# A change to a kernel

A Trainium2 kernel in raw Bass. Each change is traced through the code before it is run; then its result is given, and at the end why.

## The inputs

From the reference program:

~~~python
D_MODEL = 1024
BATCH = 1
SEQ = 256
DEPTH = 2
GRID_W = 64
CTX_LEN = 256
N_MOD = 6
EPS = 1e-6
N_EVEN = (DEPTH + 1) // 2
N_ODD = DEPTH // 2
MLA_HEADS = 8
MLA_NOPE = 64
MLA_ROPE = 32
MLA_V = 64
MLA_Q_RANK = 256
MLA_KV_RANK = 128
MLA_SCALE = (MLA_NOPE + MLA_ROPE) ** -0.5
CONV_CH = 512
CONV_WIDTH = 31
AB_IN = MLA_Q_RANK + MLA_KV_RANK + MLA_ROPE + 2 * CONV_CH
AB_MIX = MLA_HEADS * MLA_V + CONV_CH
ROPE_BASE = 10000.0
Q_BLOCK = 128
HG_HEADS = 8
HG_DK = 128
HG_DV = D_MODEL // HG_HEADS
HG_F = HG_HEADS * HG_DK
HG_V = HG_HEADS * HG_DV
HG_IN = 3 * HG_F + 2 * HG_V
HG_CHUNK = 64
PEER_HEADS = 8
PEER_NKEYS = 128
PEER_EXPERTS = PEER_NKEYS * PEER_NKEYS
PEER_QDIM = 256
PEER_HALF = PEER_QDIM // 2
PEER_TOPK = 16
PEER_BLOCK = 128
kernel_name = 'hybrid_mla_conformer_hgrn2_peer_block'
_drawn_inputs = setup_inputs
def setup_inputs(seed: int = 0) -> dict:
    key = jax.random.key(seed)
    ks = iter(jax.random.split(key, 32))
    def nrm(shape, scale):
        return jax.random.normal(next(ks), shape, jnp.float32) * scale
    def gain(shape):
        return 1.0 + nrm(shape, 0.02)
    d = D_MODEL
    return {
        'x': nrm((BATCH, SEQ, d), 1.0),
        'c': nrm((BATCH, d), 1.0),
        'ctx': nrm((BATCH, CTX_LEN, d), 1.0),
        'c_ctx': nrm((d,), 1.0),
        'ada_w': nrm((DEPTH, d, N_MOD * d), 0.5 * d ** -0.5),
        'ada_b': nrm((DEPTH, N_MOD * d), 0.02),
        'norm1_g': gain((DEPTH, d)),
        'norm2_g': gain((DEPTH, d)),
        'ab_w_in': nrm((N_EVEN, d, AB_IN), d ** -0.5),
        'mla_q_norm_g': gain((N_EVEN, MLA_Q_RANK)),
        'mla_w_uq': nrm((N_EVEN, MLA_Q_RANK, MLA_HEADS * (MLA_NOPE + MLA_ROPE)), MLA_Q_RANK ** -0.5),
        'mla_kv_norm_g': gain((N_EVEN, MLA_KV_RANK)),
        'mla_w_ukv': nrm((N_EVEN, MLA_KV_RANK, MLA_HEADS * (MLA_NOPE + MLA_V)), MLA_KV_RANK ** -0.5),
        'conv_w': nrm((N_EVEN, CONV_WIDTH, CONV_CH), CONV_WIDTH ** -0.5),
        'conv_b': nrm((N_EVEN, CONV_CH), 0.02),
        'conv_ln_g': gain((N_EVEN, CONV_CH)),
        'conv_ln_b': nrm((N_EVEN, CONV_CH), 0.02),
        'ab_w_out': nrm((N_EVEN, AB_MIX, d), AB_MIX ** -0.5),
        'hg_w_in': nrm((N_ODD, d, HG_IN), d ** -0.5),
        'hg_lower_bound': nrm((DEPTH, 2, HG_F), 0.1),
        'hg_norm_g': gain((N_ODD, HG_V)),
        'hg_w_out': nrm((N_ODD, HG_V, d), HG_V ** -0.5),
        'peer_w_q': nrm((DEPTH, d, PEER_HEADS * PEER_QDIM), d ** -0.5),
        'peer_sub_keys': nrm((DEPTH, PEER_HEADS, 2, PEER_NKEYS, PEER_HALF), PEER_HALF ** -0.5),
        'peer_u': nrm((DEPTH, PEER_EXPERTS, d), d ** -0.5),
        'peer_v': nrm((DEPTH, PEER_EXPERTS, d), 0.25),
        'final_norm_g': gain((d,)),
    }
def setup_inputs(seed=0):
    import zlib
    import numpy as np
    out = dict(_drawn_inputs(seed))
    spreads = {}
    factors = {'ctx': 3.041,
     'norm1_g': 5.707,
     'norm2_g': 6.083,
     'mla_q_norm_g': 8.0,
     'mla_kv_norm_g': 8.0,
     'conv_b': 8.0,
     'conv_ln_g': 8.0,
     'conv_ln_b': 8.0,
     'hg_lower_bound': 3.781,
     'hg_norm_g': 8.0,
     'final_norm_g': 2.8}
    for name, (base, spread) in spreads.items():
        noise = np.random.default_rng([zlib.crc32(name.encode()), seed]).standard_normal(out[name].shape)
        drawn = base * np.exp(spread * noise) if base else spread * noise
        out[name] = __import__('jax').numpy.asarray(drawn.astype(out[name].dtype))
    for name, factor in factors.items():
        out[name] = (out[name] * factor).astype(out[name].dtype)
    return out
~~~

## The kernel

This version passes the check below. Parts that the changes do not touch are left out, as marked.

~~~python
import concourse.bass as bass
from concourse import mybir
from contextlib import ExitStack
FP32 = mybir.dt.float32
U32 = mybir.dt.uint32
ALU = mybir.AluOpType
ACT = mybir.ActivationFunctionType
AX = mybir.AxisListType.X
P = 128
D = 1024
KT = D // P
T = 256
N2 = 2 * T
EPS = 1e-6
MOD_TILES = 6 * KT
HEADS = 8
NOPE, ROPE, VDIM = 64, 32, 64
QK = NOPE + ROPE
MLA_SCALE = QK ** -0.5
CONV_T = 4
TAPS = 31
HALO = TAPS // 2
CHUNK = 64
TOPK = 16
RING = 4
# ... lines 26 to 31 stand in the diff
        self.eng, self.sem, self.base, self.n = eng, sem, base, 0
    def __call__(self, ins):
        self.n += 1
        ins.then_inc(self.sem, 1)
        self.eng.wait_ge(self.sem, self.base + self.n)
def build(nc, t, out):
    with ExitStack() as whole:
        def sem(name):
            return whole.enter_context(nc.semaphore(name))
        def sb(name, shape, dt=FP32, ctx=whole):
            return ctx.enter_context(nc.sbuf_tensor(name, shape, dt))
        def ps(name, shape, ctx):
            return ctx.enter_context(nc.psum_tensor(name, shape, FP32))
        xT = sb("xT", [P, KT, N2])
        cst = sb("cst", [P, C_END])
        ones = sb("ones", [P, P])
        vecs = sb("vecs", [P, 128])
        modT = sb("modT", [P, 2, 6, KT, 2])
        gainT = sb("gainT", [P, 2, 2, KT, 2])
        wring = sb("wring", [P, RING, KT * P])
        ident = cst[:, C_ID:C_ID + P]
        V_N1, V_N2, V_FIN, V_QG, V_KVG, V_CB, V_LNG, V_LNB, V_HGN = 0, 16, 32, 40, 42, 43, 47, 51, 55
# ... lines 54 to 61 stand in the diff
            first[name] = g
            g += n
        def load_tile(sp, name, i, g):
            if g >= RING:
                sp.wait_ge(acc_ready, g - (RING - 1))
            sp.dma_start(wring[:, g % RING, :], t[name][i]).then_inc(w_loaded[g % RING], 16)
        def lin_ahead(sp, which):
            if which + 1 < len(lin):
                name, n = lin[which]
                for j in range(RING):
                    load_tile(sp, lin[which + 1][0], j, first[name] + n + j)
        def lin_loads(sp, which):
            name, n = lin[which]
            for i in range(RING, n):
                load_tile(sp, name, i, first[name] + i)
            lin_ahead(sp, which)
        def lin_matmuls(pe, which, psum, rhs, n_cols, after=None):
            name, n = lin[which]
            g0 = first[name]
            for i in range(n):
                j = i % RING
                pe.wait_ge(w_loaded[j], 16 * ((g0 + i) // RING + 1))
                pe.wait_ge(acc_free, g0 + i + 1)
                for k in range(KT):
                    last = nc.tensor.matmul(psum[:, j, 0:n_cols], wring[:, j, k * P:(k + 1) * P],
                                            rhs(k), start=(k == 0), stop=(k == KT - 1))
                last.then_inc(acc_ready, 1)
                if after:
                    after(i)
        def lin_evac(eng, which, one):
            name, n = lin[which]
            g0 = first[name]
            for i in range(n):
                eng.wait_ge(acc_ready, g0 + i + 1)
                one(i, i % RING).then_inc(acc_free, 1)
        def lin_done(eng, which, tiles=None):
            name, n = lin[which]
            eng.wait_ge(acc_free, RING + first[name] + (tiles or n))
        s_xT, s_const, s_cond, s_sc, s_mod = sem("s_xT"), sem("s_const"), sem("s_cond"), sem("s_sc"), sem("s_mod")
        a_loaded = [sem(f"a_loaded{j}") for j in range(RING)]
        a_ready, a_copied, a_turned = sem("a_ready"), sem("a_copied"), sem("a_turned")
        GROUPS = 6 * D // 512
        FIRST = RING
        assert FIRST * 512 == 2 * D
        cond = ExitStack()
        scT = sb("scT", [P, KT, 2], ctx=cond)
        adab = sb("adab", [P, 2, MOD_TILES], ctx=cond)
        def mod_finish(chain, l, parts, columns):
            n0, n = parts[0] * KT, len(parts) * KT
            chain(nc.vector.tensor_tensor(modT[:, l].rearrange("p m k c -> p (m k) c")[:, n0:n0 + n], columns,
                                          adab[:, l, n0:n0 + n].unsqueeze(2).broadcast_to([P, n, 2]), ALU.add))
            for w in range(2):
                if 3 * w + 1 in parts:
                    gain = vecs[:, (V_N1, V_N2)[w] + 8 * l:][:, 0:8].unsqueeze(2).broadcast_to([P, KT, 2])
                    chain(nc.vector.scalar_tensor_tensor(
                        out=gainT[:, l, w], in0=modT[:, l, 3 * w + 1], scalar=1.0, in1=gain,
                        op0=ALU.add, op1=ALU.mult))
        def first_modulation(aw):
            with ExitStack() as c:
                rows = sb("rows", [P, FIRST, 512], ctx=c)
                pm = ps("pm", [P, FIRST, 512], c)
                pt = ps("pt", [P, 4 * FIRST, 2], c)
                block = c.enter_context(nc.Block())
                @block.sync
                def _(sp):
                    sp.dma_start(scT[:], t["cT"]).then_inc(s_cond, 16)
                    sp.dma_start(aw[:, 0, :], t["ada_w"][0]).then_inc(a_loaded[0], 16)
                    sp.dma_start(cst[:], t["consts"]).then_inc(s_const, 16)
                    sp.dma_start(vecs[:, 0:63], t["vecs"]).then_inc(s_const, 16)
                    sp.dma_start(adab[:].rearrange("p l n -> p (l n)"), t["ada_b"]).then_inc(s_const, 16)
                    for j in range(1, FIRST):
                        sp.dma_start(aw[:, j, :], t["ada_w"][j]).then_inc(a_loaded[j], 16)
                    sp.dma_start(xT[:], t["xT"]).then_inc(s_xT, 16)
                    for j in range(RING):
                        load_tile(sp, lin[0][0], j, j)
                    for j in range(FIRST):
                        sp.wait_ge(a_ready, j + 1)
                        sp.dma_start(aw[:, j, :], t["ada_w"][FIRST + j]).then_inc(a_loaded[j], 16)
                    sp.wait_ge(s_xT, 16)
                @block.gpsimd
# ... lines 142 to 144 left out
                def _(act):
                    act.wait_ge(s_cond, 16)
                    nc.scalar.activation(scT[:], scT[:], ACT.Silu).then_inc(s_sc, 1)
                @block.tensor
                def _(pe):
# ... lines 150 to 155 left out
                    pe.wait_ge(s_sc, 1)
# ... lines 157 to 168 left out
                def _(dve):
                    chain = Chain(dve, s_mod)
                    chain(nc.vector.memset(rows[:], 0.0))
                    dve.sem_inc(acc_free, RING)
# ... lines 173 to 179 left out
        sq_ready, sum_ready, rs_ready, y_ready, root_ready = (sem(f"norm_{x}") for x in ("sq", "sum", "rs", "y", "root"))
        def norm_phase(tag, src, dst, cols, l, w, c0=0, scratch=None):
            n = norms["done"]
            norms["done"] += 1
            with ExitStack() as c:
                if scratch is None:
                    sq = sb(f"{tag}_sqb", [P, KT, cols], ctx=c)
                    rs = sb(f"{tag}_rsb", [P, cols], ctx=c)
# ... lines 188 to 191 left out
                def affine(eng, k):
                    for c2 in range(cols // T):
# ... lines 194 to 207 left out
                def _(act):
                    for k in range(KT):
                        nc.scalar.activation(sq[:, k], src[:, k, c0:c0 + cols], ACT.Square).then_inc(sq_ready, 1)
# ... lines 211 to 216 left out
                def _(pe):
                    for k in range(KT):
                        pe.wait_ge(sq_ready, KT * n + k + 1)
                        last = nc.tensor.matmul(pn[:, 0:cols], ones[:], sq[:, k], start=(k == 0), stop=(k == KT - 1))
                    last.then_inc(sum_ready, 1)
                @block.vector
                def _(dve):
                    dve.wait_ge(sum_ready, n + 1)
                    nc.vector.tensor_scalar(rs[:], pn[:, 0:cols], 1.0 / D, EPS, ALU.mult, ALU.add).then_inc(rs_ready, 1)
# ... lines 226 to 228 left out
                    for k in range(KT):
                        nc.vector.tensor_tensor(dst[:, k, 0:cols], src[:, k, c0:c0 + cols], rs[:], ALU.mult).then_inc(y_ready, 1)
# ... lines 231 to 235 left out
        def residual_evac(psum, cols, l, part):
            def one(i, j):
                for c2 in range(cols // T):
# ... lines 239 to 245 left out
        with ExitStack() as c0:
            mix = sb("mix", [P, KT, N2], ctx=c0)
            with ExitStack() as c1:
                cT = sb("cT", [P, 12, N2], ctx=c1)
                with ExitStack() as c:
                    hT = sb("hT0", [P, KT, N2], ctx=c)
                    aw = sb("aw", [P, RING, KT * 512], ctx=c)
                    first_modulation(aw)
                    norm_phase("n0", xT, hT, N2, 0, 0)
                    part = sb("mod_part", [P, RING, 2, 512], ctx=c)
                    pl = ps("pl0", [P, RING, 512], c)
                    pc = ps("pc0", [P, 4 * (GROUPS - FIRST), 2], c)
                    m_part, m_used, m_turned, m_fin = (sem(f"mod0_{x}") for x in ("part", "used", "turned", "fin"))
                    m_loaded = [sem(f"mod0_loaded{j}") for j in range(RING)]
# ... lines 260 to 265 left out
                    def _(pool):
                        for n, g in enumerate(later):
                            if n >= RING:
                                pool.wait_ge(m_used, n - RING + 1)
                                pool.dma_start(aw[:, n % RING, :], t["ada_w"][g]).then_inc(m_loaded[n % RING], 16)
                    @block.vector
                    def _(dve):
                        for n in range(len(later)):
                            if n < RING:
                                dve.wait_ge(a_loaded[n], 32)
                            else:
                                dve.wait_ge(m_loaded[n % RING], 16)
                            if n >= RING:
                                dve.wait_ge(m_turned, n - RING + 1)
                            for k in range(KT):
                                for x in range(2):
                                    w, to = aw[:, n % RING, k * 512:(k + 1) * 512], part[:, n % RING, x, :]
# ... lines 283 to 290 left out
                            dve.sem_inc(m_used, 1)
# ... lines 292 to 294 left out
                    def _(pe):
                        def turn(i):
                            n = i - 3
                            if 0 <= n < len(later):
                                pe.wait_ge(m_used, n + 1)
                                for q in range(4):
                                    for x in range(2):
                                        last = nc.tensor.matmul(pc[:, 4 * n + q, x:x + 1],
                                                                part[:, n % RING, x, q * P:(q + 1) * P],
                                                                ones[:, 0:1], start=True, stop=True)
                                last.then_inc(m_turned, 1)
                        lin_matmuls(pe, 0, pl, lambda k: hT[:, k, :], N2, after=turn)
                    @block.scalar
                    def _(act):
                        lin_evac(act, 0, lambda i, j: nc.scalar.copy(cT[:, i:i + 1, :], pl[:, j:j + 1, :]))
                mla_phase(nc, t, sem, sb, ps, cT, mix, cst, vecs, ones, ident,
                          (V_QG, V_KVG, V_CB, V_LNG, V_LNB), scT, mod_finish)
            with ExitStack() as c:
                pl = ps("pl1", [P, RING, 512], c)
# ... lines 314 to 324 left out
        uv_loaded = [sem(f"uv_loaded{j}") for j in range(SLOTS)]
        def peer_layer(l):
            which = {0: 2, 1: 6}[l]
            peer_phase(nc, t, sem, sb, ps, xT, modT, cst, ident, l, norm_phase, load_tile, lin_ahead, which,
                       first[lin[which][0]], w_loaded, wring, acc_ready, acc_free, uv_loaded)
        peer_layer(0)
        hgrn_phase(nc, t, sem, sb, ps, xT, modT, cst, vecs, ones, ident, norm_phase, lin_loads,
                   lin_matmuls, lin_evac, lin_done, residual_evac, V_HGN)
        peer_layer(1)
        s_out = sem("s_out")
# ... lines 335 to 342 left out
def mla_phase(nc, t, sem, sb, ps, cT, mix, cst, vecs, ones, ident, cols, scT, mod_finish):
    V_QG, V_KVG, V_CB, V_LNG, V_LNB = cols
    rope_rows = slice(NOPE, QK)
    with ExitStack() as c:
# ... lines 347 to 354 left out
        m1_loaded = [sem(f"m1_loaded{j}") for j in range(2)]
        m1_ready, m1_copied, m1_turned, m1_done = (sem(f"m1_{x}") for x in ("ready", "copied", "turned", "done"))
        s_w = sem("mla_w")
        s_act, s_pe, s_dve, s_pool = sem("mla_act"), sem("mla_pe"), sem("mla_dve"), sem("mla_pool")
        s_q, s_qe, s_k, s_ke, s_v = (sem(f"mla_{x}") for x in ("q", "qe", "k", "ke", "v"))
        with ExitStack() as c2:
# ... lines 361 to 369 left out
            pq = ps("mla_pq", [P, 3, 512], c2)
# ... lines 371 to 385 left out
            def _(act):
                nc.scalar.activation(lat[:], cT[:, 0:3, :], ACT.Square).then_inc(s_act, 1)
                nc.scalar.copy(KS[rope_rows, 0:T], cT[QK:P, 3, 0:T]).then_inc(s_act, 1)
                act.wait_ge(s_dve, 2)
                nc.scalar.activation(rs[:], rs[:], ACT.Sqrt).then_inc(s_act, 1)
                for h in range(HEADS):
                    act.wait_ge(s_q, h + 1)
                    nc.scalar.copy(Q[:, h, :], pq[0:QK, h % 3, :])
                    nc.scalar.copy(QS[rope_rows, h, :], pq[QK:P, h % 3, 0:T]).then_inc(s_qe, 1)
                for m in range(4):
                    act.wait_ge(s_v, m + 1)
                    nc.scalar.copy(V[:, m, :], pq[:, (HEADS + m) % 3, :]).then_inc(s_qe, 1)
            @block.tensor
            def _(pe):
# ... lines 400 to 405 left out
                for h in range(HEADS):
                    if h >= 3:
                        pe.wait_ge(s_qe, h - 2)
                    for k in range(2):
                        last = nc.tensor.matmul(pq[:, h % 3, :], wuq[:, k, h * P:(h + 1) * P], lat[:, k, :],
                                                start=(k == 0), stop=(k == 1))
                    last.then_inc(s_q, 1)
# ... lines 413 to 418 left out
                for m in range(4):
                    pe.wait_ge(s_qe, HEADS + m - 2)
                    nc.tensor.matmul(pq[:, (HEADS + m) % 3, :], lat[:, 2, m * P:(m + 1) * P], wuv[:],
                                     start=True, stop=True).then_inc(s_v, 1)
            @block.vector
            def _(dve):
# ... lines 425 to 442 left out
                def rope(h):
                    dve.wait_ge(s_qe, h + 1)
# ... lines 445 to 456 left out
        with ExitStack() as c2:
# ... lines 458 to 468 left out
            at = {x: sem(f"att_{x}") for x in ("s", "mx", "nmx", "exp", "t", "copied", "o", "rd", "norm", "sg", "gated", "conv")}
# ... lines 470 to 473 left out
            def keys(m):
# ... lines 475 to 481 left out
            def _(pe):
# ... lines 483 to 499 left out
                for u in range(len(units) + 2):
                    modulation(3 * u)
                    if u < len(units):
                        m, h = units[u]
                        lo, hi = keys(m)
# ... lines 505 to 509 left out
                    if 1 <= u <= len(units):
                        v = u - 1
                        lo, hi = keys(units[v][0])
# ... lines 513 to 519 left out
                    if u >= 2:
                        v = u - 2
                        m, h = units[v]
                        lo, hi = keys(m)
# ... lines 524 to 535 left out
            def _(act):
                nc.scalar.activation(sg[:].rearrange("p a b n -> p (a b n)"),
                                     cT[:, 8:12, :].rearrange("p a n -> p (a n)"), ACT.Sigmoid).then_inc(at["sg"], 1)
                for u in range(len(units) + 1):
                    if u < len(units):
                        lo, hi = keys(units[u][0])
# ... lines 542 to 548 left out
                    if u >= 1:
                        v = u - 1
                        lo, hi = keys(units[v][0])
# ... lines 552 to 554 left out
                        nc.scalar.copy(probT[:, v % 2, lo:hi, :], pT[:, v % 2, lo:hi, :]).then_inc(at["copied"], 1)
                    if u in copied_at:
# ... lines 557 to 560 left out
                        nc.scalar.copy(rows[0:2, g % 2, :], pm[0:2, g % 2, :]).then_inc(m1_copied, 1)
            @block.vector
            def _(dve):
# ... lines 564 to 569 left out
                for u in range(len(units) + 2):
                    if u < len(units):
                        lo, hi = keys(units[u][0])
# ... lines 573 to 584 left out
                                                        ALU.mult, ALU.add).then_inc(at["conv"], 1)
                            else:
                                dve.wait_ge(at["conv"], CONV_T * (u - 1) + i + 1)
                                nc.vector.scalar_tensor_tensor(out=conv[:, i], in0=src, scalar=w, in1=conv[:, i],
                                                               op0=ALU.mult, op1=ALU.add).then_inc(at["conv"], 1)
                    if u >= 2:
                        v = u - 2
                        m, h = units[v]
                        dve.wait_ge(at["exp"], v + 1)
                        nc.vector.reciprocal(rden[:, v % 2:v % 2 + 1], den[:, v % 2:v % 2 + 1]).then_inc(at["rd"], 1)
                        dve.wait_ge(at["o"], v + 1)
                        dve.wait_ge(at["rd"], v + 1)
                        nc.vector.tensor_scalar(O[:, m, h * VDIM:(h + 1) * VDIM], pO[:, v % 2, 0:VDIM],
                                                rden[:, v % 2:v % 2 + 1], None, ALU.mult).then_inc(at["norm"], 1)
                dve.wait_ge(m1_turned, GROUPS)
                mod_finish(Chain(dve, m1_done), 1, range(6), turned)
        with ExitStack() as c2:
            sq = sb("conv_sq", [P, CONV_T, N2], ctx=c2)
            rs = sb("conv_rs", [P, N2], ctx=c2)
            pOT = ps("pOT", [P, 4, 512], c2)
            pL = ps("pL", [P, 2, 512], c2)
            ot, ln_pe, ln_dve, ln_act = sem("ot"), sem("ln_pe"), sem("ln_dve"), sem("ln_act")
            cv = conv[:].rearrange("p c s n -> p c (s n)")
            block = c2.enter_context(nc.Block())
            @block.tensor
            def _(pe):
                for i in range(CONV_T):
                    last = nc.tensor.matmul(pL[:, 0], ones[:], cv[:, i], start=(i == 0), stop=(i == CONV_T - 1))
                last.then_inc(ln_pe, 1)
                for k in range(4):
                    for m in range(4):
                        last = nc.tensor.transpose(pOT[:, k, m * P:(m + 1) * P], O[:, m, k * P:(k + 1) * P], ident)
                    last.then_inc(ot, 1)
                for i in range(CONV_T):
                    pe.wait_ge(ln_act, i + 1)
                    last = nc.tensor.matmul(pL[:, 1], ones[:], sq[:, i], start=(i == 0), stop=(i == CONV_T - 1))
                last.then_inc(ln_pe, 1)
            @block.vector
            def _(dve):
                chain = Chain(dve, ln_dve)
                dve.wait_ge(ln_pe, 1)
                for i in range(CONV_T):
                    chain(nc.vector.scalar_tensor_tensor(out=cv[:, i], in0=pL[:, 0], scalar=-1.0 / 512,
                                                         in1=cv[:, i], op0=ALU.mult, op1=ALU.add))
                dve.wait_ge(ln_pe, 2)
                chain(nc.vector.tensor_scalar(rs[:], pL[:, 1], 1.0 / 512, EPS, ALU.mult, ALU.add))
                dve.wait_ge(ln_act, CONV_T + 1)
                chain(nc.vector.reciprocal(rs[:], rs[:]))
                for i in range(CONV_T):
                    chain(nc.vector.tensor_tensor(cv[:, i], cv[:, i], rs[:], ALU.mult))
                for k in range(4):
                    dve.wait_ge(ot, k + 1)
                    nc.vector.tensor_copy(mix[:, k, :], pOT[:, k, :])
            @block.scalar
            def _(act):
                for i in range(CONV_T):
                    act.wait_ge(ln_dve, i + 1)
                    nc.scalar.activation(sq[:, i], cv[:, i], ACT.Square).then_inc(ln_act, 1)
                act.wait_ge(ln_dve, CONV_T + 1)
                nc.scalar.activation(rs[:], rs[:], ACT.Sqrt).then_inc(ln_act, 1)
                for i in range(CONV_T):
                    act.wait_ge(ln_dve, CONV_T + 3 + i)
                    nc.scalar.activation(mix[:, 4 + i, :], cv[:, i], ACT.Silu, scale=vecs[:, V_LNG + i:V_LNG + i + 1],
                                         bias=vecs[:, V_LNB + i:V_LNB + i + 1])
def peer_phase(nc, t, sem, sb, ps, xT, modT, cst, ident, l, norm_phase, load_tile, lin_ahead, which, g0,
               w_loaded, wring, acc_ready, acc_free, uv_loaded):
    blocks = (4, 2)[l]
    cols = blocks * P
    steps = blocks * HEADS
    picks = steps * TOPK
    AHEAD = 2
    HEADS_AHEAD = 1 if blocks == 4 else 2
    SBUFS = HEADS_AHEAD
    LINKS = 24
    SCORES_READ, MAX_KNOWN = 9, 17
    def loads_before(j):
        return 0 if l == 0 else (4 * HEADS * TOPK - j + SLOTS - 1) // SLOTS
    with ExitStack() as c:
        Y = sb(f"Y{l}", [P, blocks, D], ctx=c)
        hT = sb(f"h2T{l}", [P, KT, cols], ctx=c)
# ... lines 665 to 670 stand in the diff
        diag = sb(f"diag{l}", [P, DIAGS, P], ctx=c)
        rest = sb(f"rest{l}", [P, 2, P], ctx=c)
        sv = sb(f"sv{l}", [P, 2, TOPK], ctx=c)
        si = sb(f"si{l}", [P, 2, TOPK], U32, ctx=c)
        sif = sb(f"sif{l}", [P, 2, TOPK], ctx=c)
        cand = sb(f"cand{l}", [P, TOPK, TOPK], ctx=c)
        cand2 = sb(f"cand2{l}", [P, TOPK, TOPK], ctx=c)
        pos = sb(f"pos{l}", [P, TOPK], U32, ctx=c)
        pij = sb(f"pij{l}", [P, 2, TOPK], U32, ctx=c)
        pf = sb(f"pf{l}", [P, 2, TOPK], ctx=c)
        hot = sb(f"hot{l}", [P, 2, TOPK, TOPK], ctx=c)
        e2 = sb(f"e2{l}", [P, 2, TOPK], ctx=c)
        idx = sb(f"idx{l}", [P, steps, TOPK], U32, ctx=c)
        gate = sb(f"gate{l}", [P, steps, TOPK], ctx=c)
        nmax = sb(f"nmax{l}", [P, steps], ctx=c)
        den = sb(f"den{l}", [P, steps], ctx=c)
        dots = sb(f"dots{l}", [P, 2, TOPK], ctx=c)
        gelu = sb(f"gelu{l}", [P, DIAGS], ctx=c)
        coef = sb(f"coef{l}", [P, DIAGS], ctx=c)
        pY = ps(f"pY{l}", [P, 2, D], c)
        pq = ps(f"pq{l}", [P, 2, 512], c)
        psc = ps(f"psc{l}", [P, blocks, 2, P], c)
        iota = cst[:, C_IOTA:C_IOTA + TOPK]
# ... lines 694 to 713 stand in the diff
            for n in range(picks):
                s, k = divmod(n, TOPK)
                if k == 0:
                    pool.wait_ge(s_top, (s + 1) * LINKS)
                if n >= SLOTS:
                    pool.wait_ge(s_pick, n - SLOTS + 1)
                nc.gpsimd.indirect_dma_start(
                    out=uv[:, n % SLOTS, :], out_offset=None, in_=t[f"uv{l}"],
                    in_offset=bass.IndirectOffsetOnAxis(ap=idx[:, s, k:k + 1], axis=0)
                ).then_inc(uv_loaded[n % SLOTS], 16)
        @block.tensor
# ... lines 725 to 738 stand in the diff
                for b in range(blocks):
                    for i in range(2):
                        last = nc.tensor.matmul(psc[:, b, i, :], qT[:, i, b * P:(b + 1) * P], keys[:, h % 2, i, :],
                                                start=True, stop=True)
                last.then_inc(s_sc, 1)
            def turn_back(b):
                pe.wait_ge(s_added, 7 * blocks + b + 1)
                if b >= 1:
                    pe.wait_ge(s_out, b)
                for k in range(KT):
                    last = nc.tensor.transpose(turned(b)[:, k, :], Y[:, b, k * P:(k + 1) * P], ident)
                last.then_inc(s_turned, 1)
            queries(0, 0)
            queries(0, 1)
            scores(0)
            for n in range(2 * blocks):
                if n >= 2:
                    pe.wait_ge(s_tre, n - 1)
                for k in range(4):
                    last = nc.tensor.transpose(pY[:, n % 2, k * P:(k + 1) * P],
                                               hT[:, 4 * (n % 2) + k, (n // 2) * P:(n // 2 + 1) * P], ident)
                last.then_inc(s_tr, 1)
            for h in range(1, HEADS_AHEAD):
                queries(h, 0)
                queries(h, 1)
                scores(h)
            pe.wait_ge(s_tre, 2 * blocks)
            for n in range(picks):
                s, k = divmod(n, TOPK)
                h, b = divmod(s, blocks)
                if h + HEADS_AHEAD < HEADS:
                    if (b, k) == (0, 4):
                        queries(h + HEADS_AHEAD, 0)
                    if (b, k) == (0, 12):
                        queries(h + HEADS_AHEAD, 1)
                    if (b, k) == (1, 4):
                        scores(h + HEADS_AHEAD)
                if h == HEADS - 1 and b >= 1 and k == 13:
                    turn_back(b - 1)
                pe.wait_ge(s_diag, n + 1)
                if k == 0 and s >= 2:
                    pe.wait_ge(s_added, s - 1)
                for half in range(2):
                    last = nc.tensor.matmul(pY[:, s % 2, half * 512:(half + 1) * 512], diag[:, n % DIAGS, :],
                                            uv[:, n % SLOTS, D + half * 512:D + (half + 1) * 512],
                                            start=(k == 0), stop=(k == TOPK - 1), skip_group_check=True)
                last.then_inc(s_pick, 1)
            turn_back(blocks - 1)
# ... lines 787 to 796 stand in the diff
                    act.wait_ge(s_top, ((h - SBUFS + 1) * blocks - 1) * LINKS + SCORES_READ)
                nc.scalar.copy(S[:, h % SBUFS], psc[:]).then_inc(s_sce, 1)
            def exponentials(s):
                act.wait_ge(s_top, s * LINKS + MAX_KNOWN)
                nc.scalar.activation(gate[:, s, :], gate[:, s, :], ACT.Exp, bias=nmax[:, s:s + 1],
                                     accum_out=den[:, s:s + 1]).then_inc(s_exp, 1)
            queries(0, 0)
            queries(0, 1)
            scores(0)
            for n in range(2 * blocks):
                act.wait_ge(s_tr, n + 1)
                nc.scalar.copy(H2[:, n // 2, (n % 2) * 512:(n % 2 + 1) * 512], pY[:, n % 2, 0:512]).then_inc(s_tre, 1)
            for h in range(1, HEADS_AHEAD):
                queries(h, 0)
                queries(h, 1)
                scores(h)
            for s in range(AHEAD):
                exponentials(s)
            for n in range(picks):
                s, k = divmod(n, TOPK)
                h, b = divmod(s, blocks)
                if h + HEADS_AHEAD < HEADS:
                    if (b, k) == (0, 8):
                        queries(h + HEADS_AHEAD, 0)
                    if (b, k) == (1, 0):
                        queries(h + HEADS_AHEAD, 1)
                    if (b, k) == (1, 8):
                        scores(h + HEADS_AHEAD)
                r = n % DIAGS
                act.wait_ge(s_dot, n + 1)
                nc.scalar.activation(gelu[:, r:r + 1], dots[:, s % 2, k:k + 1], ACT.Gelu).then_inc(s_gelu, 1)
                if k == 0:
                    act.wait_ge(s_gate, s + 1)
                act.wait_ge(s_gelu, n + 1)
                nc.scalar.activation(coef[:, r:r + 1], gelu[:, r:r + 1], ACT.Copy, scale=gate[:, s, k:k + 1]).then_inc(s_coef, 1)
                if n >= DIAGS:
                    act.wait_ge(s_pick, n - DIAGS + 1)
                act.wait_ge(s_coef, n + 1)
                nc.scalar.activation(diag[:, r, :], ident, ACT.Copy, scale=coef[:, r:r + 1]).then_inc(s_diag, 1)
                if k == 13 and s + AHEAD < steps:
                    exponentials(s + AHEAD)
        @block.vector
        def _(dve):
            v = nc.vector
            q4 = [P, 2, TOPK, TOPK]
            cf, cf2 = (x[:].rearrange("p a b -> p (a b)") for x in (cand, cand2))
            links = {"n": 0}
            def link(ins):
                links["n"] += 1
                ins.then_inc(s_top, 1)
            def linked():
                if links["n"]:
                    dve.wait_ge(s_top, links["n"])
            def topk(s, part):
                h, b = divmod(s, blocks)
                scored = S[:, h % SBUFS, b]
                top = gate[:, s, :]
                if part == 0:
                    dve.wait_ge(s_sce, h + 1)
                    linked()
                    link(v.max(out=sv[:, 0, 0:8], in_=scored[:, 0]))
                    linked()
                    link(v.max_index(out=si[:, 0, 0:8], in_max=sv[:, 0, 0:8], in_values=scored[:, 0]))
                if part == 1:
                    linked()
                    link(v.match_replace(out=rest[:, 0], in_to_replace=sv[:, 0, 0:8], in_values=scored[:, 0], imm_value=NEG))
                    link(v.max(out=sv[:, 1, 0:8], in_=scored[:, 1]))
                if part == 2:
                    linked()
                    link(v.max(out=sv[:, 0, 8:16], in_=rest[:, 0]))
                    link(v.max_index(out=si[:, 1, 0:8], in_max=sv[:, 1, 0:8], in_values=scored[:, 1]))
                if part == 3:
                    linked()
                    link(v.match_replace(out=rest[:, 1], in_to_replace=sv[:, 1, 0:8], in_values=scored[:, 1], imm_value=NEG))
                    link(v.max_index(out=si[:, 0, 8:16], in_max=sv[:, 0, 8:16], in_values=rest[:, 0]))
                if part == 4:
                    linked()
                    link(v.max(out=sv[:, 1, 8:16], in_=rest[:, 1]))
                if part == 5:
                    linked()
# ... lines 877 to 966 left out
def hgrn_phase(nc, t, sem, sb, ps, xT, modT, cst, vecs, ones, ident, norm_phase, lin_loads, lin_matmuls,
# ... lines 968 to 970 left out
    with ExitStack() as c:
        QG = sb("QG", [P, 2 * HEADS, T], ctx=c)
        OT = QG[:, 0:HEADS, :]
        with ExitStack() as c1:
# ... lines 975 to 988 left out
            with ExitStack() as c2:
                hT = sb("h1T", [P, KT, N2], ctx=c2)
                norm_phase("n1", xT, hT, N2, 1, 0)
# ... lines 992 to 997 left out
                pl = ps("plh", [P, RING, 512], c2)
                pi = ps("pi", [P, 2, 512], c2)
                s_w, s_wi, s_lb, s_e, s_i, s_ie, s_ln = (sem(f"hg_{x}") for x in ("w", "wi", "lb", "e", "i", "ie", "ln"))
# ... lines 1001 to 1011 left out
                def _(pe):
                    def values(half):
                        pe.wait_ge(s_wi, 16 * (half + 1))
                        for m in range(4):
# ... lines 1016 to 1018 left out
                            for k in range(KT):
                                last = nc.tensor.matmul(pi[:, n % 2, :], hT[:, k, m * P:(m + 1) * P], wi[:, k, :],
                                                        start=(k == 0), stop=(k == KT - 1))
                            last.then_inc(s_i, 1)
                    lin_matmuls(pe, 3, pl, lambda k: hT[:, k, :], N2)
                    values(0)
                    lin_matmuls(pe, 4, pl, lambda k: hT[:, k, 0:T], T)
                    values(1)
                @block.scalar
                def _(act):
# ... lines 1029 to 1034 left out
                    def values_evac(half):
                        for m in range(4):
                            act.wait_ge(s_i, 4 * half + m + 1)
                            nc.scalar.copy(VI[:, m, half * 512:(half + 1) * 512],
                                           pi[:, m % 2, :]).then_inc(s_ie, 1)
                    values_evac(0)
                    lin_evac(act, 4, lambda i, j: nc.scalar.copy(QG[:, i:i + 1, :], pl[:, j:j + 1, 0:T]))
# ... lines 1042 to 1072 left out
            with ExitStack() as c2:
# ... lines 1074 to 1084 left out
                s = {x: sem(f"gla_{x}") for x in ("zero", "pt", "kot", "pa", "am", "ds", "c", "o", "oc", "ex", "qk", "kin", "dec")}
# ... lines 1086 to 1096 left out
                def _(act):
# ... lines 1098 to 1111 left out
                    for h in range(HEADS + 1):
                        if h + AHEAD < HEADS:
                            exponentials(h + AHEAD)
                        if h < HEADS:
                            for d in two:
# ... lines 1117 to 1119 left out
                                nc.scalar.copy(koT[h % 2][d][:], pK[d][:]).then_inc(s["kot"], 1)
                        if h >= 1:
                            act.wait_ge(s["o"], h)
                            nc.scalar.copy(OT[:, h - 1], pO[:, 0:T]).then_inc(s["oc"], 1)
# ... lines 1124 to 1162 left out
                def _(pe):
# ... lines 1164 to 1171 left out
                    def output(h):
# ... lines 1173 to 1181 left out
                        for d in two:
                            for i in range(4):
                                ch = ORDER[d][CTX_CHUNKS + i]
                                cols = slice(ch * CHUNK, (ch + 1) * CHUNK)
                                last = nc.tensor.matmul(pO[:, cols], ST[e][d][:, 3 + i, :], qin[:, h % (2 + AHEAD), d, cols],
# ... lines 1187 to 1213 left out
        with ExitStack() as c1:
            sq = sb("osq", [P, HEADS, T], ctx=c1)
            on = sb("on", [P, HEADS, T], ctx=c1)
            M = T // P
# ... lines 1218 to 1220 left out
            pl = ps("plo", [P, RING, 512], c1)
            pR = ps("pR", [P, HEADS * M], c1)
            r_sq, r_sum, r_root, r_dve, r_gated = (sem(f"r_{x}") for x in ("sq", "sum", "root", "dve", "gated"))
            r_diag, r_wide, r_on = sem("r_diag"), sem("r_wide"), sem("r_on")
# ... lines 1225 to 1237 left out
            def _(dve):
# ... lines 1239 to 1244 left out
                for q in range(PAIRS):
                    cols = slice(2 * M * q, 2 * M * (q + 1))
                    v.tensor_tensor(diag[:, cols], ident.unsqueeze(1).broadcast_to([P, 2 * M, P]),
                                    rs[:, cols].unsqueeze(2).broadcast_to([P, 2 * M, P]), ALU.mult).then_inc(r_diag, 1)
# ... lines 1249 to 1273 left out
def host_arrays(a):
# ... lines 1275 to 1279 left out
    def cols(v):
# ... lines 1281 to 1287 left out
    o["ada_b"] = cols(f["ada_b"].reshape(-1))
    w = f["ab_w_in"][0]
    kr = w[:, 384:416]
    o["w_in"] = tiles(np.concatenate([w[:, :384], w[:, 320:384], kr, swapped(kr), w[:, 416:]], axis=1))
# ... lines 1292 to 1299 left out
    o["w_out"] = tiles(f["ab_w_out"][0])
    hg = f["hg_w_in"][0]
    o["hg_zz"] = tiles(hg[:, 1024:3072])
    o["hg_qg"] = tiles(np.concatenate([hg[:, 0:1024], hg[:, 4096:5120]], axis=1))
    o["hg_i"] = hg[:, 3072:4096].reshape(KT, P, D).transpose(1, 0, 2)
    o["hg_out"] = tiles(f["hg_w_out"][0])
    o["hg_lb"] = f["hg_lower_bound"].reshape(2, 2, KT, P).transpose(3, 0, 1, 2)
    for l in range(2):
        o[f"peer_q{l}"] = tiles(f["peer_w_q"][l])
        o[f"keys{l}"] = f["peer_sub_keys"][l].reshape(16, P, P).transpose(2, 0, 1)
        o[f"uv{l}"] = np.concatenate([f["peer_u"][l], f["peer_v"][l]], axis=1)
    o["vecs"] = np.concatenate([cols(f[k].reshape(-1)) for k in (
# ... lines 1312 to 1341 left out
~~~

## The check

Each version is built for the chip and then run in the instruction-level simulator with its race detector on. The run must end, and the outputs must be finite and agree with the reference within bounds. A version can fail by a data race, a semaphore race, a deadlock, NaN or inf, wrong values, a read of memory that it has not written, or a refusal by the build. The simulator fills memory that was never written with NaN and refuses most reads of bytes that still belong to an earlier tile.

## Change 1, to the kernel above

~~~diff
--- before.py
+++ after.py
@@ -26,6 +26,7 @@
 NEG = -3.0e38
 C_ID, C_MASK, C_IOTA, C_COS, C_SIN, C_END = 0, 128, 384, 400, 656, 912
 SLOTS = 8
+HELD = (8, 12)
 DIAGS = 8
 class Chain:
     def __init__(self, eng, sem, base=0):
@@ -54,8 +55,8 @@
         w_loaded = [sem(f"w_loaded{j}") for j in range(RING)]
         acc_ready = sem("acc_ready")
         acc_free = sem("acc_free")
-        lin = [("w_in", 12), ("w_out", 8), ("peer_q0", 16),
-               ("hg_zz", 16), ("hg_qg", 16), ("hg_out", 8), ("peer_q1", 16)]
+        lin = [("w_in", 12), ("w_out", 8), ("peer_q0", 16 - HELD[0]),
+               ("hg_zz", 16), ("hg_qg", 16), ("hg_out", 8), ("peer_q1", 16 - HELD[1])]
         first = {}
         g = 0
         for name, n in lin:
@@ -665,6 +666,7 @@
         norm_phase(f"np{l}", xT, hT, cols, l, 1)
         H2 = sb(f"H2{l}", [P, blocks, D], ctx=c)
         uv = sb(f"uv{l}", [P, SLOTS, 2 * D], ctx=c)
+        held = sb(f"held{l}", [P, HELD[l], KT * P], ctx=c)
         qT = sb(f"qT{l}", [P, 2, cols], ctx=c)
         keys = sb(f"keys{l}", [P, 2, 2, P], ctx=c)
         S = sb(f"S{l}", [P, SBUFS, blocks, 2, P], ctx=c)
@@ -694,20 +696,28 @@
         s_tr, s_tre, s_sc, s_sce, s_top, s_hot, s_exp, s_den, s_gate = (
             sem(f"p{l}_{x}") for x in ("tr", "tre", "sc", "sce", "top", "hot", "exp", "den", "gate"))
         s_keys = [sem(f"p{l}_keys{j}") for j in range(2)]
+        s_held, s_q, s_qe = sem(f"p{l}_held"), sem(f"p{l}_q"), sem(f"p{l}_qe")
         s_dot, s_gelu, s_coef, s_diag, s_pick, s_added, s_turned, s_out = (
             sem(f"p{l}_{x}") for x in ("dot", "gelu", "coef", "diag", "pick", "added", "turned", "out"))
         block = c.enter_context(nc.Block())
         def turned(b):
             return pq[:].rearrange("p a (k n) -> p (a k) n", n=P)
+        def in_ring(j):
+            return j if j < RING else j - HELD[l]
+        def is_held(j):
+            return RING <= j < RING + HELD[l]
         @block.sync
         def _(sp):
-            for h in range(HEADS):
-                if h >= 2:
-                    sp.wait_ge(s_sc, h - 1)
+            for h in range(2):
+                sp.dma_start(keys[:, h], t[f"keys{l}"][:, 2 * h:2 * h + 2, :]).then_inc(s_keys[h], 16)
+            for j in range(HELD[l]):
+                sp.dma_start(held[:, j, :], t[f"peer_q{l}"][RING + j]).then_inc(s_held, 16)
+            for h in range(2, HEADS):
+                sp.wait_ge(s_sc, h - 1)
                 sp.dma_start(keys[:, h % 2], t[f"keys{l}"][:, 2 * h:2 * h + 2, :]).then_inc(s_keys[h % 2], 16)
-                if h >= 2:
-                    for j in (2 * h, 2 * h + 1):
-                        load_tile(sp, f"peer_q{l}", j, g0 + j)
+                for j in (2 * h, 2 * h + 1):
+                    if not is_held(j):
+                        load_tile(sp, f"peer_q{l}", j, g0 + in_ring(j))
             lin_ahead(sp, which)
         @block.gpsimd
         def _(pool):
@@ -725,14 +735,21 @@
         def _(pe):
             def queries(h, i):
                 j = 2 * h + i
-                pe.wait_ge(w_loaded[(g0 + j) % RING], 16 * ((g0 + j) // RING + 1))
-                pe.wait_ge(acc_free, RING + g0 + j - 1)
+                g = g0 + in_ring(j)
+                if is_held(j):
+                    pe.wait_ge(s_held, 16 * HELD[l])
+                    w = held[:, j - RING, :]
+                else:
+                    pe.wait_ge(w_loaded[g % RING], 16 * (g // RING + 1))
+                    w = wring[:, g % RING, :]
+                if h >= 1:
+                    pe.wait_ge(s_qe, j - 1)
                 for k in range(KT):
-                    last = nc.tensor.matmul(pq[:, i, 0:cols], wring[:, (g0 + j) % RING, k * P:(k + 1) * P], hT[:, k, :],
+                    last = nc.tensor.matmul(pq[:, i, 0:cols], w[:, k * P:(k + 1) * P], hT[:, k, :],
                                             start=(k == 0), stop=(k == KT - 1))
-                last.then_inc(acc_ready, 1)
+                last.then_inc(s_q, 1)
             def scores(h):
-                pe.wait_ge(acc_free, RING + g0 + 2 * h + 2)
+                pe.wait_ge(s_qe, 2 * h + 2)
                 pe.wait_ge(s_keys[h % 2], 16 * (h // 2 + 1))
                 if h >= 1:
                     pe.wait_ge(s_sce, h)
@@ -787,10 +804,14 @@
         @block.scalar
         def _(act):
             def queries(h, i):
-                act.wait_ge(acc_ready, g0 + 2 * h + i + 1)
+                act.wait_ge(s_q, 2 * h + i + 1)
+                if not is_held(2 * h + i):
+                    act.sem_inc(acc_ready, 1)
                 if h >= 1:
                     act.wait_ge(s_sc, h)
-                nc.scalar.copy(qT[:, i, :], pq[:, i, 0:cols]).then_inc(acc_free, 1)
+                nc.scalar.copy(qT[:, i, :], pq[:, i, 0:cols]).then_inc(s_qe, 1)
+                if not is_held(2 * h + i):
+                    act.sem_inc(acc_free, 1)
             def scores(h):
                 act.wait_ge(s_sc, h + 1)
                 if h >= SBUFS:
~~~

### Trace

1. Hunks in order.
 - `HELD = (8, 12)` is a new module constant.
 - `lin` now counts `peer_q0` as 8 and `peer_q1` as 4, which moves every later `first` value.
 - `held{l}` is a new SBUF tile of `[P, HELD[l], 1024]` fp32.
 - `s_held`, `s_q`, `s_qe`, `in_ring` and `is_held` are new. The SP loop is split into first keys, held loads, then later keys with ring loads.
 - PE `queries` picks `held` or `wring`, waits on `s_qe` and increments `s_q`. `scores` waits on `s_qe`.
 - ACT `queries` waits on `s_q`, gives `acc_ready` and `acc_free` by `sem_inc`, and puts `s_qe` on the copy.

2. Ring numbering. `first` becomes w_in 0, w_out 12, peer_q0 20, hg_zz 28, hg_qg 44, hg_out 60, peer_q1 68, end 72. `lin_matmuls` indexes `wring[:, j]` with `j = i % RING`, which needs starts divisible by 4. All of them are.

3. Which tiles pass through the ring. In layer 0, `is_held` is true for j = 4..11, so `in_ring` gives 0..3 for j = 0..3 and 4..7 for j = 12..15, g = 20..27. In layer 1, j = 4..15 is held and g = 68..71. Each g occurs once and the totals, 8 and 4, match `lin`.

4. Contents of `held`. SP writes `held[:, j, :]` from tile `RING + j`, and PE reads `held[:, j - RING, :]` for query j. Query 4 reads index 0 = tile 4. Query 11 reads index 7 = tile 11. In layer 1, query 15 reads index 11 = tile 15. The host array still has 16 tiles, since `tiles(f["peer_w_q"][l])` is unchanged. The destination row has 1024 elements, as a `wring` slot has. The operand is fp32 in SBUF from partition 0, legal as a stationary operand.

5. Is one semaphore for 8 or 12 DMAs in flight safe? The Trainium skill's DMA text warns that an intermediate count does not tell which bytes have landed. PE waits for `16 * HELD[l]`, 128 or 192, which is the sum of all full increments. No partial wait exists, so every held tile has landed.

6. SBUF space, layer 0, bytes per partition.
 - Whole: xT 16384, cst 3648, ones 512, vecs 512, modT 768, gainT 256, wring 16384. Sum 38464.
 - Peer, large: Y, hT and H2 49152, uv 65536, held 32768, qT 4096, keys 2048, S (one buffer) 4096, diag 4096. Sum 161792.
 - Peer, small: rest 1024, sv/si/sif 384, cand and cand2 2048, pos 64, pij and pf 256, hot 2048, e2 128, idx 2048, gate 2048, nmax and den 256, dots 128, gelu and coef 64. Sum 10496.
 - Total 210752. The skill's SBUF page puts usable space at about 208 KiB, so about 2,000 bytes remain. Even if `scT` (64) and `adab` (384) were still open, the total is 211200.

7. Layer 1 space. Y, hT and H2 24576, uv 65536, held 49152, qT 2048, keys 2048, S 4096, diag 4096 give 151552. The small tiles are 5952 + 2368. With 38464 the total is 198336, which fits. PSUM is untouched: pY 4 banks, pq 2, psc at most 2.

8. Could an earlier owner of `held` bytes still be active? `norm_phase` allocates `sq` and `rs` in its own stack and finishes its block before `held` is made. Prefetches in flight from `lin_ahead` target only `wring`. The bytes are free when SP starts.

9. `w_loaded` in layer 0. g = 20..23 are loaded by `lin_ahead(sp, 1)`. For j = 0, PE waits `w_loaded[0] >= 16 * 6`, the sixth load of slot 0 (g = 0,4,..,20). For j = 12, g = 24 waits for 16 * 7. The SP load for g = 24 first waits `acc_ready >= 21`.

10. Does `acc_ready >= 21` still prove that the slot was read? It was 20 after w_out. ACT gives the 21st after `act.wait_ge(s_q, 1)`, and `s_q` rides on query 0's last matmul. Although `sem_inc` is a sequencer instruction, the preceding wait carries the matmul's completion. The overwrite of slot 0 is ordered. j = 13, 14 and 15 need 22, 23 and 24, given by queries 1, 2 and 3.

11. The next prefetch, `lin_ahead(sp, 2)`, loads g = 28..31 and waits `acc_ready` 25..28. These come from queries 12..15, the readers of those slots. The final value 28 equals `first["hg_zz"]`.

12. `acc_free` is incremented by `sem_inc` after the copy is issued, possibly before the copy completes. Does anything use it as completion? Within peer_phase, PE now waits only on `s_qe`, which is attached to the copy itself. The next printed use is `lin_matmuls(pe, 3, ...)`, wanting 29 for i = 0, in a later block with other PSUM tiles. The count is then 4 + 28 = 32, so i = 0..3 pass and i = 4 needs 33 from the first evacuation. The early increment guards no bytes.

13. `pq` reuse. Query 0 and query 1 write separate banks of a freshly allocated tile, after the norm block. Query 2 waits `s_qe >= 1`, the copy of query 0. Query 3 waits for 2; query 15 waits for 14, the copy of query 13. `turned` reuses `pq` only after `scores(7)`, which waited `s_qe >= 16`.

14. `qT` reuse. `scores(h)` waits `s_qe >= 2h + 2`, both halves complete. ACT overwrites only after `s_sc >= h`. The ACT→ACT case needs nothing more, because `s_sc` implies the earlier copies.

15. Key slots. h = 0 and 1 load at once. h = 2 waits `s_sc >= 1`, so slot 0 has been read and its 16 received. h = 7 waits for 6, that is `scores(5)`. The two-slot counts `16 * (h // 2 + 1)` still match.

16. Deadlock trial. SP at h = 6 needs `s_sc >= 5`, from `scores(4)`, and `acc_ready` 21 and 22, given at the start. PE reaches `queries(6, 0)` after `scores(5)`, whose keys SP loaded at h = 5. At h = 7, SP needs `scores(5)` again and `acc_ready` 23, 24. In layer 1 with `HEADS_AHEAD = 2`, PE runs queries 2 and 3 early; they use `held`, whose loads precede any SP wait. No cycle appears.

17. Semaphore supply. Six are added; the printed ones sum to about 144 of the 256 on the core, of which some are reserved. Names `p0_q`, `p0_qe` and `p0_held` collide with none printed. `act.sem_inc` has the form of the working `dve.sem_inc`. The DVE part of peer_phase is partly left out and cannot be searched for `acc_*` waits.

18. Weighing. No fault was found. The riskiest new access is the SP overwrite of `wring` slot 0 for g = 24, closed by `act.wait_ge(s_q, 2 * h + i + 1)` before `act.sem_inc(acc_ready, 1)`. The remaining risk is the narrow layer 0 space margin of about 2 KiB. The forecast is that the version passes.

Verdict before the run: it passes the check (chance of passing: 88 in 100).

### Result

The version passed the check. It also gave the right result on a Trainium2 chip.

## Why change 1 passed

A near version failed with a data race:

~~~text
RaceCondition: Single-core race (core 0)
WRITE(wring) without proper synchronization with prior op READ(wring) which is PE instruction #1536, but this WRITE is only synchronized with PE instructions through #1519. The current op is SDMA packets on HWDGE queue of SP (qSPDynamicHW) engines 0,1,2,3,4,5,6,7,8,9,10,11,12,13,14,15 (#73 on engine 0).
Prior Instruction I-6113 :  PE Matmult wait:S[p0_qe]>=11 out=[dt.float32@pq0_set:[[1024, 128], [1, 512]]] in=[dt.float32@h2T0_set:[[4096, 128], [1, 512]], dt.float32@wring_set:[[4096, 128], [1, 128]]] start_tensor_calc=True stop_tensor_calc=False tile_size=(128, 128) tile_position=(0, 0) 
[cut]
~~~

From that version to this one:

~~~diff
--- before.py
+++ after.py
@@ -749,6 +749,4 @@
                                             start=(k == 0), stop=(k == KT - 1))
                 last.then_inc(s_q, 1)
-                if not is_held(j):
-                    pe.sem_inc(acc_ready, 1)
             def scores(h):
                 pe.wait_ge(s_qe, 2 * h + 2)
@@ -808,4 +806,6 @@
             def queries(h, i):
                 act.wait_ge(s_q, 2 * h + i + 1)
+                if not is_held(2 * h + i):
+                    act.sem_inc(acc_ready, 1)
                 if h >= 1:
                     act.wait_ge(s_sc, h)
~~~

The weak place is the ring prefetch at the end of layer 0. `lin_ahead(sp, which)` loads g = 28 to 31 over the slots read by queries 12 to 15. SP's last key wait, `s_sc >= 6`, covers only heads 0 to 5, that is queries 0 to 11. The load of g = 28 is therefore held back only by `acc_ready >= 25`.

That 25th increment now comes from ACT, after `act.wait_ge(s_q, 2 * h + i + 1)`. `s_q` rides on the last matmul through `last.then_inc(s_q, 1)`, so the count means that the slot has been read. The old kernel had `last.then_inc(acc_ready, 1)` on the matmul itself.

The near version gave the count with `pe.sem_inc(acc_ready, 1)` behind the matmuls. The Trainium skill's PSUM page says that the sequencer waits only for earlier instructions to be dispatched, not completed, and this rule decides the case. The message fits. The matmul waits `S[p0_qe]>=11`, which is query 12 (`j - 1`), and it reads slot 0. The unordered write is a DMA on SP's queue into `wring`, likely the load of g = 28. PE was synchronized only through #1519, short of #1536.

The trace in hindsight. The forecast was right. Steps 10 and 11 decided it: step 10 saw that the wait on `s_q` carries completion, and step 11 applied the counts 25 to 28 to the readers, queries 12 to 15.

Step 16 is false in "queries 2 and 3 early; they use `held`". With RING 4, `is_held(2)` and `is_held(3)` are false, so both read `wring` (g = 70 and 71).

Step 18 is false in "The riskiest new access is the SP overwrite of `wring` slot 0 for g = 24". That load also waits `s_sc >= 5`, which already implies that query 0 finished. The exposed overwrites are g = 28 to 31.

The pass settles the space margin of step 6. It also settles step 17's doubt over the omitted DVE lines.

To carry over. When a semaphore count moves from a matmul to a separate `sem_inc`, check that the engine issuing it has first waited, directly or through other engines' waits, on a semaphore attached to that matmul or a later one or to a drain behind it, or, if it is the matmul's own engine, has first passed such a wait or an explicit drain. Then find the overwrite for which this count is the only guard, here the prefetch after the last key wait.
